# A change to a kernel

A Trainium2 kernel in Tile. Each change is traced through the code before it is run; then its result is given, and at the end why.

## The inputs

From the reference program:

~~~python
D_MODEL = 1024
BATCH = 1
SEQ = 1024
DEPTH = 1
DEC_BATCH = 1
DEC_SEQ = 64
PAST_LEN = 512
CHUNK = 64
Q_BLOCK = 128
EPS = 1e-6
MLA_HEADS = 4
Q_LORA = 384
KV_LORA = 256
QK_NOPE = 128
QK_ROPE = 64
QK_DIM = QK_NOPE + QK_ROPE
V_DIM = 128
ROPE_THETA = 10000.0
MLA_WIDTH = MLA_HEADS * V_DIM
GLA_HEADS = 4
GLA_DK = 64
GLA_DV = 128
GLA_GATE_RANK = 16
GLA_TAU = 16.0
GLA_WIDTH = GLA_HEADS * GLA_DV
MIX_WIDTH = MLA_WIDTH + GLA_WIDTH
IN_SPLITS = (Q_LORA, KV_LORA, QK_ROPE, GLA_HEADS * GLA_DK, GLA_HEADS * GLA_DK, GLA_WIDTH, GLA_GATE_RANK, GLA_WIDTH)
IN_COLS = Q_LORA + KV_LORA + QK_ROPE + 2 * GLA_HEADS * GLA_DK + GLA_WIDTH + GLA_GATE_RANK + GLA_WIDTH
D_FF = 4 * D_MODEL
kernel_name = 'hymba_mla_gla_adaln_stream_step'
_drawn_inputs = setup_inputs
def setup_inputs(seed: int = 0) -> dict:
    key = jax.random.key(seed)
    ks = jax.random.split(key, 28)
    def nrm(k, shape, s):
        return jax.random.normal(k, shape, jnp.float32) * s
    def gain(k, shape):
        return 1.0 + 0.02 * jax.random.normal(k, shape, jnp.float32)
    return {
        'x_prompt': nrm(ks[0], (BATCH, SEQ, D_MODEL), 1.0),
        'x_sample': nrm(ks[1], (DEC_BATCH, DEC_SEQ, D_MODEL), 1.0),
        'cache_mla_latent': nrm(ks[2], (DEPTH, DEC_BATCH, PAST_LEN, KV_LORA), 1.0),
        'cache_mla_krope': nrm(ks[3], (DEPTH, DEC_BATCH, PAST_LEN, QK_ROPE), 1.0),
        'state_gla': nrm(ks[4], (DEPTH, DEC_BATCH, GLA_HEADS, GLA_DK, GLA_DV), 1.0),
        'c_prompt': nrm(ks[5], (BATCH, D_MODEL), 1.0),
        'c_sample': nrm(ks[6], (DEC_BATCH, D_MODEL), 1.0),
        'w_ada': nrm(ks[7], (DEPTH, D_MODEL, 6 * D_MODEL), D_MODEL ** -0.5),
        'b_ada': nrm(ks[8], (DEPTH, 6 * D_MODEL), 0.02),
        'g_norm1': gain(ks[9], (DEPTH, D_MODEL)),
        'w_in': nrm(ks[10], (DEPTH, D_MODEL, IN_COLS), D_MODEL ** -0.5),
        'g_q_lora': gain(ks[11], (DEPTH, Q_LORA)),
        'w_uq': nrm(ks[12], (DEPTH, Q_LORA, MLA_HEADS * QK_DIM), Q_LORA ** -0.5),
        'g_kv_lora': gain(ks[13], (DEPTH, KV_LORA)),
        'w_ukv': nrm(ks[14], (DEPTH, KV_LORA, MLA_HEADS * (QK_NOPE + V_DIM)), KV_LORA ** -0.5),
        'g_q_head': gain(ks[15], (DEPTH, QK_DIM)),
        'g_k_head': gain(ks[16], (DEPTH, QK_DIM)),
        'w_gate_up': nrm(ks[17], (DEPTH, GLA_GATE_RANK, GLA_HEADS * GLA_DK), GLA_GATE_RANK ** -0.5),
        'b_gate_up': nrm(ks[18], (DEPTH, GLA_HEADS * GLA_DK), 0.1),
        'g_gla_out': gain(ks[19], (DEPTH, GLA_WIDTH)),
        'w_out': nrm(ks[20], (DEPTH, MIX_WIDTH, D_MODEL), MIX_WIDTH ** -0.5),
        'g_norm2': gain(ks[21], (DEPTH, D_MODEL)),
        'w_up': nrm(ks[22], (DEPTH, D_MODEL, D_FF), D_MODEL ** -0.5),
        'w_down': nrm(ks[23], (DEPTH, D_FF, D_MODEL), D_FF ** -0.5),
    }
def setup_inputs(seed=0):
    import zlib
    import numpy as np
    out = dict(_drawn_inputs(seed))
    spreads = {}
    factors = {'cache_mla_krope': 4.311,
     'g_norm1': 3.115,
     'g_q_lora': 24.199,
     'g_kv_lora': 7.148,
     'g_q_head': 25.071,
     'g_k_head': 23.158,
     'g_gla_out': 22.333,
     'g_norm2': 10.261}
    for name, (base, spread) in spreads.items():
        noise = np.random.default_rng([zlib.crc32(name.encode()), seed]).standard_normal(out[name].shape)
        drawn = base * np.exp(spread * noise) if base else spread * noise
        out[name] = __import__('jax').numpy.asarray(drawn.astype(out[name].dtype))
    for name, factor in factors.items():
        out[name] = (out[name] * factor).astype(out[name].dtype)
    return out
~~~

## The kernel

This version passes the check below. Parts that the changes do not touch are left out, as marked.

~~~python
from contextlib import ExitStack
import numpy as np
import concourse.bass as bass
import concourse.tile as tile
from concourse import mybir
from concourse.masks import make_identity
from concourse._compat import with_exitstack
F32 = mybir.dt.float32
F32R = mybir.dt.float32r
I32 = mybir.dt.int32
AF = mybir.ActivationFunctionType
ALU = mybir.AluOpType
# ... lines 13 to 15 left out
P = 128
D = 1024
# ... lines 18 to 26 left out
TILES = [(i * P, P) for i in range(8)] + [(SEQ, DEC)]
UNITS = [(0, 1), (2, 3), (4, 5), (6, 7), (8,)]
HT = TOK // 2
# ... lines 30 to 36 left out
def interleave(gens, rest=()):
# ... lines 38 to 41 left out
    while any(s not in rest for s in streams):
        able = [s for s in streams if s.cond is None or s.cond()]
# ... lines 44 to 57 left out
def layer(ctx: ExitStack, tc: tile.TileContext, I, O):
    nc = tc.nc
    ACT, DVE, POOL, PE, SP = nc.scalar, nc.vector, nc.gpsimd, nc.tensor, nc.sync
    const = ctx.enter_context(tc.tile_pool(reuse_waits="tile", name="const", bufs=1))
# ... lines 62 to 67 left out
    def tp_bank():
        return psT.tile([P, 512], F32, name="tp")
    def g_bank():
        return psG.tile([P, 512], F32, name="g")
    def mm3(out, ah, al, bh, bl, first, last, more=False):
        PE.matmul(out, lhsT=ah, rhs=bh, start=first, stop=False, skip_group_check=more)
        PE.matmul(out, lhsT=ah, rhs=bl, start=False, stop=False, skip_group_check=more)
        PE.matmul(out, lhsT=al, rhs=bh, start=False, stop=last, skip_group_check=more)
    def heads(ap):
        return ap.rearrange("p (h t) -> p h t", h=H)
    def split(hi, lo, src, eng):
        ACT.copy(hi, src)
        eng.tensor_tensor(out=lo, in0=src, in1=f32(hi), op=ALU.subtract)
    def sub(out, a, b, eng):
        eng.tensor_tensor(out=out, in0=a, in1=b, op=ALU.subtract)
    vs = const.tile([91, P], F32, name="vs")
    SP.dma_start(vs, I["vecs"])
    ident = const.tile([P, P], F32, name="ident")
    make_identity(nc, ident)
    mhalf = const.tile([P, 4], F32, name="mhalf")
    POOL.memset(mhalf, -0.5)
    scT = const.tile([P, KT, 32], F32, name="scT")
    POOL.memset(scT, 0.0)
    ones = const.tile([P, P], F32, name="ones")
    POOL.memset(ones, 1.0)
    def rstd(out, ss, n, w, inv, eps=EPS):
        POOL.tensor_scalar(out=out, in0=ss, scalar1=inv, scalar2=eps, op0=ALU.mult, op1=ALU.add)
        POOL.tensor_tensor(out=out, in0=out, in1=mhalf[:n, :w], op=ALU.pow)
    vT = const.tile([P, 91], F32, name="vT")
    pv = tp_bank()
    PE.transpose(pv[:, 0:91], vs, ident[:91, :91])
    DVE.tensor_copy(vT, pv[:, 0:91])
    cT, g1T, g2T, bT = vT[:, 0:16], vT[:, 16:24], vT[:, 24:32], vT[:, 32:80]
    gqlT, gkvT, gglT, gqhT, gkhT = vT[:, 80:83], vT[:, 83:85], vT[:, 85:89], vT[:, 89:90], vT[:, 90:91]
    tc.keep_in_program_order(ACT.activation(scT[:, :, 0:2], cT.rearrange("p (s k) -> p k s", s=2), AF.Silu))
    tc.keep_in_program_order(ACT.preload_act_table_set("natural_log_exp_and_others"))
    modT = const.tile([P, 6, KT, 2], F32, name="modT")
    G12 = const.tile([P, 2, KT, 2], F32, name="G12")
    kraw = const.tile([P, 13, 64], F32, name="kraw")
    mscq = const.tile([P, 9], F32, name="mscq")
    cq_d = dram.tile([P, 3, TOK], F32, name="cq_d")
    lat_d = dram.tile([P, 2, TOK], F32, name="lat_d")
    r_d = dram.tile([P, H, TOK], F32, name="r_d")
    mix_d = dram.tile([P, 8, TOK], F32, name="mix_d")
    u_d = dram.tile([7, 16, P, HT], F32, name="u_d")
    x2_d = dram.tile([P, 8, TOK], F32, name="x2_d")
    def mod_rows(m, k):
        return I["w_ada"][k * P:(k + 1) * P, m * D:(m + 1) * D]
    def mod_vec(m, wpool, tag, mpool, bank, ahead, was=None, after=3500):
        wait = 3500 if was is None else 1000
        was = dict(was or {})
        def load(k):
            was[k] = wpool.tile([P, D], F32, name=tag)
            SP.dma_start(was[k], mod_rows(m, k))
        for k in range(ahead):
            load(k)
        acc = None
        for k in range(KT):
            yield 0, wait, None
            wait = min(wait, after)
            if acc is None:
                acc = bank()
            for j in range(4):
                mm = PE.matmul(acc[32 * j:32 * j + 32, 0:256], lhsT=scT[:, k, :], rhs=was[k][:, 256 * j:256 * (j + 1)],
                               start=(k == 0), stop=(k == KT - 1), tile_position=(0, 32 * j))
                if not ahead:
                    tc.keep_in_program_order(mm)
            if k + ahead < KT and ahead:
                load(k + ahead)
            yield 500, 0, None
        ms = mpool.tile([P, 256], F32, name="lat", bufs=1)
        ACT.copy(ms, acc[:, 0:256])
        yield 0, 1000, None
        tp = tp_bank()
        for hf in range(2):
            PE.transpose(tp[:, hf * P:(hf + 1) * P], ms[:, hf * P:(hf + 1) * P], ident)
        src = tp[:, 0:256].rearrange("p (h j r) -> p j h r", h=2, r=32)[:, :, :, 0:2]
        bia = bT[:, 8 * m:8 * m + 8].rearrange("p (j h s) -> p j h s", h=2, s=1).broadcast_to([P, 4, 2, 2])
        DVE.tensor_tensor(out=modT[:, m].rearrange("p (j h) s -> p j h s", h=2), in0=src, in1=bia, op=ALU.add)
        if m in (1, 4):
            i, gT = (0, g1T) if m == 1 else (1, g2T)
            DVE.tensor_scalar(out=G12[:, i], in0=modT[:, m], scalar1=1.0, scalar2=None, op0=ALU.add)
            DVE.tensor_tensor(out=G12[:, i], in0=G12[:, i],
                              in1=gT.rearrange("p (k s) -> p k s", s=1).broadcast_to([P, KT, 2]), op=ALU.mult)
        yield 300, 0, None
    wctx = ctx.enter_context(ExitStack())
# ... lines 154 to 173 stand in the diff
            if u + 3 < len(units):
                load(u + 3)
            yield 0, 1500, None
        groups[key] = (wh, wl)
    done = set()
    def has(*keys):
        return lambda: all(k in done or k in groups for k in keys)
    hctx = ctx.enter_context(ExitStack())
    dp = hctx.enter_context(tc.tile_pool(reuse_waits="tile", name="dp", bufs=2, side="right"))
    hpool = hctx.enter_context(tc.tile_pool(reuse_waits="tile", name="hpool", bufs=1, side="right"))
    actx = ctx.enter_context(ExitStack())
    def attn_pool(name, bufs):
        return actx.enter_context(tc.tile_pool(reuse_waits="tile", name=name, bufs=bufs))
    gctx = ExitStack()
    gqkp = gctx.enter_context(tc.tile_pool(reuse_waits="tile", name="gqkp", bufs=1))
    ada = [hpool.tile([P, KT, D // 2], F32, name="ada", tag="hl"), gqkp.tile([P, KT, D // 2], F32, name="ada", tag="gqk")]
    h, gqk = {}, []
    def w_in_cols(a, b):
        return I["w_in"][:, a:b]
    GROUPS = [("A0", 704, 960), ("A1", 960, 1216), ("B1", 1480, 1744), ("B0", 1216, 1480), ("C0", 1744, 2000),
              ("C1", 2000, 2256), ("D1", 384, 704)]
    def loader():
        for j, (key, a, b) in enumerate(GROUPS):
            if j >= 2:
                yield from load_group(key, w_in_cols(a, b), 8, b - a, after=has("end " + GROUPS[j - 2][0]))
        yield from load_group("UK", I["w_ukv"], 2, 1024, step=1, after=has("end C1"))
        yield from load_group("UQ", I["w_uq"], 3, 768, step=1, after=has("end D1"))
    def columns(key, m, c0, cn):
        wh, wl = groups[key]
        ms = slice(P * m, P * m + P)
        ps = mm_bank()
        for kt in range(KT):
            mm3(ps[:, :cn], wh[:, kt, ms], wl[:, kt, ms], h["h"][:, kt, c0:c0 + cn], h["l"][:, kt, c0:c0 + cn],
                kt == 0, kt == KT - 1)
            yield 480, 0, None
        return ps[:, :cn]
    def rows(key, off, n, w):
        wh, wl = groups[key]
        ps = mm_bank()
        for kt in range(KT):
            mm3(ps[:n, :w], h["h"][:, kt, off:off + n], h["l"][:, kt, off:off + n], wh[:, kt, :w], wl[:, kt, :w],
                kt == 0, kt == KT - 1)
            yield w * 1.25, 0, None
        return ps[:n, :w]
    with ExitStack() as sctx:
        xp = sctx.enter_context(tc.tile_pool(reuse_waits="tile", name="xp0", bufs=1))
        hf = xp.tile([P, KT, TOK], F32, name="hf")
        bcs = {}
        def load_x(c):
            c0, cn = CHUNKS[c]
            for k in (0, 4):
                SP.dma_start(hf[:, k:k + 4, c0:c0 + cn],
                             I["x_T"][k * P:(k + 4) * P, c0:c0 + cn].rearrange("(k p) n -> p k n", p=P))
        def load_mod(hf):
            for k in range(0, KT, 2):
                SP.dma_start(ada[hf][:, k:k + 2], I["w_ada"][k * P:(k + 2) * P, D + 512 * hf:D + 512 * hf + 512]
                             .rearrange("(k p) n -> p k n", p=P))
        raw0 = sctx.enter_context(tc.tile_pool(reuse_waits="tile", name="raw0", bufs=1))
        first = {}
        def load_first(hf):
            for j in range(2):
                t = (raw0 if hf == j == 0 else rawp).tile([P, 4, 256], F32, name="raw")
                for u in (2 * hf, 2 * hf + 1):
                    first[j, u] = t[:, 2 * (u - 2 * hf):2 * (u - 2 * hf) + 2]
                    _, a, b = GROUPS[j]
                    SP.dma_start(first[j, u], w_in_cols(a, b)[2 * u * P:2 * u * P + 2 * P].rearrange("(k p) n -> p k n", p=P))
        def split_first(hf, j):
            for u in (2 * hf, 2 * hf + 1):
                wh, wl = groups[GROUPS[j][0]]
                hi, lo, raw = wh[:, 2 * u:2 * u + 2], wl[:, 2 * u:2 * u + 2], first.pop((j, u))
                mm = ACT.copy(hi, raw)
                m2 = DVE.tensor_tensor(out=lo, in0=raw, in1=f32(hi), op=ALU.subtract)
                if hf == 0:
                    tc.keep_in_program_order(mm)
                    tc.keep_in_program_order(m2)
            done.add(f"half {hf} {j}")
        def first_groups():
            yield 0, 1000, has("mod 1 1")
            for j in range(2):
                split_first(1, j)
                yield 0, 700, None
        def scales(c, between=None):
            c0, cn = CHUNKS[c]
            sq = xp.tile([P, KT, 384], F32, name="sq")
            for k in (0, 4):
                mm = ACT.activation(sq[:, k:k + 4, :cn], hf[:, k:k + 4, c0:c0 + cn], AF.Square)
                if c == 0:
                    tc.keep_in_program_order(mm)
            yield 600, 1000, None
            for a, n in ((0, 2), (0, 1), (4, 2), (4, 1)) if c == 0 else ((0, 4), (0, 2), (0, 1)):
                mm = DVE.tensor_tensor(out=sq[:, a:a + n, :cn], in0=sq[:, a:a + n, :cn],
                                       in1=sq[:, a + n:a + 2 * n, :cn], op=ALU.add)
                if c == 0:
                    tc.keep_in_program_order(mm)
            yield 300, 1500 if c == 0 else 3000, None
            blocks = [(o, min(P, cn - o)) for o in range(0, cn, P)]
            pm = tp_bank()
            halves = (0, 4) if c == 0 else (0,)
            for j, (o, n) in enumerate(blocks):
                for k in halves:
                    mm = PE.matmul(pm[:n, j:j + 1], lhsT=sq[:, k, o:o + n], rhs=ones[:, 0:1], start=(k == 0),
                                   stop=(k == halves[-1]))
                    if c == 0:
                        tc.keep_in_program_order(mm)
            st = xp.tile([P, 3], F32, name="st", bufs=2)
            def pin(mm):
                if c == 0:
                    tc.keep_in_program_order(mm)
# ... lines 282 to 285 left out
            dg = xp.tile([P, 3, P], F32, name="dg")
            for j, (o, n) in enumerate(blocks):
                DVE.tensor_scalar(out=dg[:n, j, :n], in0=ident[:n, :n], scalar1=st[:n, j:j + 1], scalar2=None, op0=ALU.mult)
            yield 0, 1500 if c == 0 else 2000, None
            bcs[c] = g_bank()
            for j, (o, n) in enumerate(blocks):
                mm = PE.matmul(bcs[c][:, o:o + n], lhsT=ones[:n, :], rhs=dg[:n, j, :n], start=True, stop=True)
# ... lines 293 to 302 left out
        def normed(c):
            c0, cn = CHUNKS[c]
            bc = bcs.pop(c)
            for k in range(KT):
                yield 600, 0, has(f"mod 1 {k // 4}")
# ... lines 308 to 316 left out
        def start():
# ... lines 318 to 324 left out
            acc = g_bank()
            for j in range(2):
                groups[GROUPS[j][0]] = [wp.tile([P, 8, 256], F32R, name=n) for n in ("wh", "wl")]
# ... lines 328 to 336 left out
            yield 0, 0, has("mod 1 0")
# ... lines 338 to 349 left out
        def scale_rows(hf, acc, ks):
            for k in ks:
                for j in range(4):
                    mm = PE.matmul(acc[32 * j:32 * j + 32, 0:P], lhsT=scT[:, k, :], rhs=ada[hf][:, k, P * j:P * j + P],
# ... lines 354 to 356 left out
        def scale_end(hf, acc):
# ... lines 358 to 361 left out
            tp = tp_bank()
            mm = PE.transpose(tp[:, 0:P], ms, ident)
# ... lines 364 to 375 left out
        def scale():
            yield 0, 0, has("mod 1 0")
            acc = g_bank()
# ... lines 379 to 384 left out
        def shifts():
            yield 0, 1000, has("half 1 1", "h 1")
            load_x(2)
            yield from mod_vec(0, rawp, "raw", dp, mm_bank, 3, after=1500)
            sh = modT[:, 0]
            split(h["h"][:, :, TOK:], h["l"][:, :, TOK:], sh, DVE)
            done.add("shift")
            for c in range(3):
                c0, cn = CHUNKS[c]
                yield 2000, 0, has(f"qk {c}")
# ... lines 395 to 417 left out
        def qk():
            c0, cn = CHUNKS[0]
            banks = [(2 * g + m, g, m, mm_bank()[:, :cn]) for g in range(2) for m in range(2)]
            for hf in range(2):
                for i, g, m, ps in banks:
                    yield 0, 0, has(f"half {hf} {g}", f"h 0 {hf}")
                    wh, wl = groups[f"A{g}"]
                    ms = slice(P * m, P * m + P)
                    for kt in range(4 * hf, 4 * hf + 4):
                        mm3(ps, wh[:, kt, ms], wl[:, kt, ms], h["h"][:, kt, c0:c0 + cn], h["l"][:, kt, c0:c0 + cn],
                            kt == 0, kt == KT - 1)
                        yield 480, 0, None
                    if hf:
                        for a, b in pieces(c0, c0 + cn):
                            ACT.activation(qk_place((i + 2) % 4, a, b), ps[:, a - c0:b - c0], AF.Copy,
                                           scale=0.125 if g == 0 else 1.0)
            done.add("qk 0")
            for c, (c0, cn) in list(enumerate(CHUNKS))[1:]:
                for g in range(2):
                    yield 600, 1000, has(f"A{g}", f"h {c}", *(["shift"] if c == 2 else []))
                    scale = 0.125 if g == 0 else 1.0
                    for m in range(2):
                        ps = yield from columns(f"A{g}", m, c0, cn + (2 if c == 2 else 0))
                        r = 2 * (1 - g) + m
                        if c < 2:
                            for a, b in pieces(c0, c0 + cn):
                                ACT.activation(qk_place(r, a, b), ps[:, a - c0:b - c0], AF.Copy, scale=scale)
                            continue
                        add = xp.tile([P, 2], F32, name="add", bufs=2)
                        DVE.tensor_scalar(out=add, in0=ps[:, cn:], scalar1=scale, scalar2=None, op0=ALU.mult)
                        for s, a, b in spans(c):
                            ACT.activation(qk_place(r, a, b), ps[:, a - c0:b - c0], AF.Identity,
                                           bias=add[:, s:s + 1], scale=scale)
                        old = qk_place(r, 0, c0)
                        DVE.tensor_scalar(out=old, in0=old, scalar1=add[:, 0:1], scalar2=None, op0=ALU.add)
                    if c == 2:
                        done.add(f"end A{g}")
                done.add(f"qk {c}")
        weights = Stream(loader())
        interleave([start(), scale(), first_groups(), weights, shifts(), qk()], rest=(weights,))
    gqk = gqk[0]
    with gctx:
        big = gctx.enter_context(tc.tile_pool(reuse_waits="tile", name="big", bufs=1))
        gw = gctx.enter_context(tc.tile_pool(reuse_waits="tile", name="gw", bufs=2))
        sm = gctx.enter_context(tc.tile_pool(reuse_waits="tile", name="smg", bufs=2))
        gkv_bc = dp.tile([P, 256], F32, name="gkv_bc", bufs=1)
        past = {}
# ... lines 465 to 467 left out
        load_past(0, dp.tile([P, 256], F32, name="past", bufs=1))
# ... lines 469 to 480 left out
        indi = big.tile([P, 2], F32, name="indi")
        ACT.dma_start(indi, I["gla_ind"])
# ... lines 483 to 489 left out
        def main():
            yield 0, 0, has("B1")
            for c in range(3):
# ... lines 493 to 495 left out
                for part in (tl[:2], tl[2:]) if c < 2 else (tl,):
                    for i, off, n in part:
                        ps = yield from rows("B1", off, n, 264)
                        gvs[i] = gw.tile([P, 512], F32, name="gv", bufs=7)
                        gl = sm.tile([P, 16], F32, name="gl")
                        DVE.tensor_copy(gl[:n], ps[:, 248:264])
                        ACT.copy(gvs[i][:n, 264:512], ps[:, 0:248])
                        tp = tp_bank()
                        PE.transpose(tp[0:16, 0:n], gl[:n], ident[:n, :n])
                        DVE.tensor_copy(glr[0:16, off - c0:off - c0 + n], tp[0:16, 0:n])
                    t0, tn = part[0][1], sum(n for _, _, n in part)
                    for p in range(2):
                        z = g_bank()
                        PE.matmul(z[:, :tn], lhsT=wg[:, p * P:(p + 1) * P], rhs=glr[:, t0 - c0:t0 - c0 + tn],
# ... lines 510 to 512 left out
                        ACT.activation(a[:, :tn], a[:, :tn], AF.Exp, scale=-1.0)
# ... lines 514 to 520 left out
                for i, off, n in tl:
                    yield 0, 0, has("B0")
# ... lines 523 to 525 left out
            done.update(("end B0", "end B1"))
        def gate_cols():
            for g in range(2):
                yield 2000, 0, has(f"C{g}")
# ... lines 530 to 535 left out
                done.add(f"end C{g}")
        def latents():
            yield 2000, 0, has("D1")
            for i in (8, 0, 1, 2, 3, 4, 5, 6, 7):
# ... lines 540 to 556 left out
                while len(tails) > (0 if i == 7 else 1):
                    j, o2, n2, c2 = tails.pop(0)
                    tp = tp_bank()
                    for b in range(2):
                        PE.transpose(tp[:, b * P:b * P + n2], c2[:n2, b * P:(b + 1) * P], ident[:n2, :n2])
                    cl = dp.tile([P, 2, P], F32, name="cl", bufs=1)
                    for b in range(2):
                        ACT.activation(cl[:, b, :n2], tp[:, b * P:b * P + n2], AF.Copy, scale=gkvT[:, b:b + 1])
# ... lines 565 to 567 left out
            done.add("end D1")
        tails = []
        def gla():
            tails = []
            def begin(u):
                off, n = TILES[UNITS[u][0]]
                nt = len(UNITS[u])
                w = nt * n
# ... lines 576 to 578 left out
                def prep(hf):
# ... lines 580 to 584 left out
                    for r in range(2):
                        ACT.activation(dv[:, :, r], dv[:, :, r], AF.Exp, scale=(2 * r - 1) / 16.0)
                    kv = gqk[:, 4 * off:4 * off + 2 * (2 * w + hf)].rearrange("p (g z) -> p g z", g=2)[:, :, 0:2 * w]
                    DVE.tensor_tensor(out=dv, in0=dv, in1=kv.rearrange("p g (x s h) -> p s x g h", s=2, h=hf)[:, 0], op=ALU.mult)
                    return d
                pr = gw.tile([P, 2, 2 * P], F32, name="pr", bufs=1)
                DVE.tensor_tensor(out=pr[:, :, :w], in0=q, in1=k, op=ALU.mult)
                halves = [64 >> lv for lv in range(7) if 2 * (64 >> lv) <= n]
                ready = [prep(halves[0])]
                be = sm.tile([P, 2, 2], F32, name="be")
                DVE.tensor_scalar(out=be[:, :, :nt], in0=b.rearrange("p c (a t) -> p c a t", t=n)[:, :, :, n - 1],
                                  scalar1=1.0 / 16, scalar2=None, op0=ALU.mult)
                E1 = gw.tile([P, 2, 2 * P], F32, name="E1")
                ACT.activation(E1[:, :, :w], b, AF.Exp, scale=1.0 / 16)
                kk = gw.tile([P, 2, 2 * P], F32, name="kk", bufs=1)
                for p in range(2):
                    for a in range(nt):
                        ACT.activation(kk[:, p, n * a:n * a + n], b[:, p, n * a:n * a + n], AF.Exp, bias=be[:, p, a:a + 1],
                                       scale=-1.0 / 16)
                return q, k, prep, pr, halves, ready, E1, kk
            def state(i, n, a, E1, kt_, sb_old, sb_new):
                gv = gvs[i]
                sp = g_bank()
                for p in range(2):
                    PE.matmul(sp[:, 256 * p:256 * p + 256], lhsT=kt_[:n, P * p:P * p + P],
                              rhs=gv[:n, 256 * p:256 * p + 256], start=True, stop=True)
                for p in range(2):
                    for j in range(2):
                        ps, cs = slice(64 * j, 64 * j + 64), slice(P * j, P * j + P)
                        src = sp[ps, 256 * p + P * j:256 * p + P * j + P]
                        if i == 0:
                            ACT.copy(sb_new[ps, p, cs], src)
                        else:
                            DVE.scalar_tensor_tensor(out=sb_new[ps, p, cs], in0=sb_old[ps, p, cs],
                                                     scalar=E1[ps, p, n * a + n - 1:n * a + n], in1=src,
                                                     op0=ALU.mult, op1=ALU.add)
                if i >= 7:
                    dst = O["st_s"] if i == 8 else O["st_p"]
                    for p in range(2):
                        for j in range(2):
                            SP.dma_start(dst[2 * p + j], sb_new[64 * j:64 * j + 64, p, P * j:P * j + P])
            def out(i, n, a, qe, ST, sb_old):
                gv = gvs[i]
                o = mm_bank()
                for p in range(2):
                    if i != 0:
                        PE.matmul(o[:n, 256 * p:256 * p + 256], lhsT=qe[:, p, n * a:n * a + n], rhs=sb_old[:, p, :],
                                  start=True, stop=False)
                    for j in range(2):
                        hd = 2 * p + j
                        PE.matmul(o[:n, P * hd:P * hd + P], lhsT=ST[:n, a, hd, :n], rhs=gv[:n, P * hd:P * hd + P],
                                  start=(i == 0), stop=(i == 0 or j == 1))
                og = gw.tile([P, 512], F32, name="og", bufs=2)
                s4 = sm.tile([P, 8], F32, name="s4")
                for hd in range(H):
                    ACT.activation(og[:n, P * hd:P * hd + P], o[:n, P * hd:P * hd + P], AF.Square,
                                   accum_out=s4[:n, hd:hd + 1])
                rstd(s4[:n, 4:8], s4[:n, 0:4], n, 4, 1.0 / P)
                DVE.tensor_tensor(out=heads(og)[:n], in0=heads(o)[:n],
                                  in1=s4[:n, 4:8].rearrange("p (h t) -> p h t", t=1).broadcast_to([n, H, P]), op=ALU.mult)
                tails.append((TILES[i][0], n, og))
            def tail():
                off, n, og = tails.pop(0)
                tp = tp_bank()
                for hd in range(H):
                    PE.transpose(tp[:, P * hd:P * hd + n], og[:n, P * hd:P * hd + P], ident[:n, :n])
                mo = gw.tile([P, H, P], F32, name="mog", bufs=1)
                for hd in range(H):
                    ACT.activation(mo[:, hd, :n], tp[:, P * hd:P * hd + n], AF.Copy, scale=gglT[:, hd:hd + 1])
                SP.dma_start(mix_d[:, 4:8, off:off + n], mo[:, :, :n])
            def can(u):
                return has(*(f"gates {i}" for i in UNITS[u]))
            begun = None
            for u, tl in enumerate(UNITS):
                n, nt = TILES[tl[0]][1], len(tl)
                w = n * nt
                if begun is None:
                    yield 0, 500, can(u)
                    begun = begin(u)
                    yield 0, 2500, None
# ... lines 665 to 678 stand in the diff
                if len(ready) == 1:
                    ready.append(prep(halves[1]))
                kts = []
                yield 300, 1000, None
                for lv, hf in enumerate(halves):
                    d, nb = ready.pop(0), n // (2 * hf)
                    if lv + 2 < len(halves):
                        ready.append(prep(halves[lv + 2]))
                    elif begun is None:
                        if u + 1 < len(UNITS) and can(u + 1)():
                            begun = begin(u + 1)
                    else:
                        begun[5].append(begun[2](begun[4][1]))
                    sc = [(mm_bank if lv % 2 else g_bank)()[:, 0:2 * nt * (n // 2)].rearrange("p (a c t) -> p a c t", a=nt, c=2)
                          for j in range(2)]
                    dv = d.rearrange("p (c a x r h) -> p c a x r h", c=2, a=nt, r=2, h=hf)
                    for a in range(nt):
                        for p in range(2):
                            for j in range(2):
                                rs = slice(64 * j, 64 * j + 64)
                                PE.matmul(sc[j][:n, a, p].rearrange("p (b h) -> p b h", h=hf),
                                          lhsT=d[rs, w * p + n * a:w * p + n * a + n],
                                          rhs=dv[rs, p, a, :, 1], start=True, stop=True)
                    for j in range(2):
                        src = sc[j][:n].rearrange("p a c (b h) -> p (a c) b h", h=hf)
                        to = ST[:n, 0:nt].rearrange("p a (c j) t -> p j (a c) t", j=2)[:, j][:, :, :n] \
                            .rearrange("p g (b r h) -> p r g b h", r=2, h=hf)[:, 1]
                        if nb == 1:
                            ACT.copy(to[:hf], src[:hf])
                        else:
                            mlv = 6 - (hf.bit_length() - 1)
                            DVE.copy_predicated(to, masks[:n, mlv, :n // 2].rearrange("p (o b h) -> p o b h", o=1, h=hf)
                                                .broadcast_to([n, 2 * nt, nb, hf]), src)
                    yield 600, 2200, None
                    if lv < nt:
                        tp = tp_bank()
                        for p in range(2):
                            PE.transpose(tp[:n, P * p:P * p + P], kk[:, p, n * lv:n * lv + n], ident)
                        kts.append(gw.tile([P, 256], F32, name="kt_", bufs=2))
                        ACT.copy(kts[lv][:n], tp[:n, 0:256])
                    if lv == 2:
                        i = tl[0]
                        yield 0, 0, has(f"v {i}")
                        olds = (SBk[2], SBk[1]) if i == 8 else (SBk[i % 2], SBk[(i + 1) % 2])
                        state(i, n, 0, E1, kts[0], *olds)
                    if lv >= 3 and tails:
                        tail()
                for a, i in enumerate(tl):
                    yield 0, 0, has(f"v {i}")
                    out(i, n, a, qe, ST, olds[a])
                    yield 850, 300, None
                if nt == 2:
                    state(tl[1], n, 1, E1, kts[1], olds[1], olds[0])
                done.update(f"gla {i}" for i in tl)
            yield 0, 3000, None
            while tails:
                tail()
            done.add("gla out")
        def gates():
            yield 0, 2000, has("end C1", "gla out")
            for i, (off, n) in enumerate(TILES):
                r, mx = (gw.tile([P, 512], F32, name="gv", bufs=7) for _ in range(2))
                SP.dma_start(heads(r)[:, :, :n], r_d[:, :, off:off + n])
                SP.dma_start(heads(mx)[:, :, :n], mix_d[:, 4:8, off:off + n])
                yield 0, 1000, None
                r, mx = (heads(t)[:, :, :n] for t in (r, mx))
                ACT.activation(r, r, AF.Silu)
                (DVE if i % 2 else DVE).tensor_tensor(out=r, in0=r, in1=mx, op=ALU.mult)
                SP.dma_start(mix_d[:, 4:8, off:off + n], r)
        lats = Stream(latents())
        interleave([weights, gla(), main(), gate_cols(), gates(), lats], rest=(weights, lats))
    awb = attn_pool("awb", 1)
    kvA = attn_pool("kvA", 1)
    kw = attn_pool("kw", 2)
    SP.dma_start(kraw[:, 8:12], I["cache_mla_krope"].rearrange("(t p) d -> p t d", p=P))
    tabk = awb.tile([P, 8, 2, 64], F32, name="tabk")
    grow = awb.tile([P, 2, 64], F32, name="grow")
    epsq = awb.tile([P, 9], F32, name="epsq")
    SP.dma_start(grow[:, 0], I["g_q_head"][:, P:192].broadcast_to([P, 64]))
    ACT.dma_start(grow[:, 1], I["g_k_head"][:, P:192].broadcast_to([P, 64]))
# ... lines 759 to 761 left out
        DVE.tensor_tensor(out=t, in0=t, in1=grow[:, w:w + 1].broadcast_to([P, 16, 64]), op=ALU.mult)
# ... lines 763 to 770 left out
    def get_T(pool, src, nb, off, n, tag):
        raw = pool.tile([P, nb, P], F32, name=tag, bufs=2)
        SP.dma_start(raw[:, :, :n], src[:, :, off:off + n])
# ... lines 774 to 778 left out
        DVE.tensor_tensor(out=cl[:, :, :n], in0=raw[:, :, :n], in1=f32(ch[:, :, :n]), op=ALU.subtract)
        return ch, cl
    def keys_values(lh, ll, ki, tab, n, kv, slot):
# ... lines 782 to 788 left out
        DVE.tensor_tensor(out=a[:n, 0], in0=kraw[:n, ki], in1=tabk[:n, tab, 0], op=ALU.mult)
        DVE.tensor_tensor(out=t_[:n, 0], in0=kraw[:n, ki], in1=tabk[:n, tab, 1], op=ALU.mult)
        DVE.tensor_tensor(out=R[:n, 0, :, 0:32], in0=a[:n, :, 0:32].broadcast_to([n, 2, 32]),
                          in1=t_[:n, :, 32:64].broadcast_to([n, 2, 32]), op=ALU.subtract)
        DVE.tensor_tensor(out=R[:n, 0, :, 32:64], in0=a[:n, :, 32:64].broadcast_to([n, 2, 32]),
                          in1=t_[:n, :, 0:32].broadcast_to([n, 2, 32]), op=ALU.add)
        kr = kw.tile([P, H, P], F32, name="krt", bufs=1)
        for g in range(2):
            pk = g_bank()
# ... lines 798 to 809 left out
        DVE.tensor_tensor(out=kn[:n], in0=kn[:n], in1=rs, op=ALU.mult)
        DVE.tensor_tensor(out=kr[:n], in0=R[:n].rearrange("p t d c -> p t (d c)").broadcast_to([n, H, P]),
                           in1=rs, op=ALU.mult)
        cs = slice(P * slot, P * slot + n)
        yield 0, 4500, None
        tp = heads(tp_bank())
        for hd in range(H):
            PE.transpose(tp[:, hd, :n], kn[:n, hd], ident[:n, :n])
        ACT.activation(kv.kh[:, :, cs], tp[:, :, :n], AF.Copy, scale=gkhT)
        DVE.scalar_tensor_tensor(out=kv.kl[:, :, cs], in0=tp[:, :, :n], scalar=gkhT, in1=f32(kv.kh[:, :, cs]),
                                 op0=ALU.mult, op1=ALU.subtract)
        yield 450, 800, None
        tp = heads(tp_bank())
        for hd in range(H):
            PE.transpose(tp[:, hd, :n], kr[:n, hd], ident[:n, :n])
        ACT.copy(kv.kr[:, :, cs], tp[:, :, :n])
        DVE.tensor_tensor(out=kv.kr[64:P, :, cs], in0=tp[64:P, :, :n], in1=f32(kv.kr[64:P, :, cs]), op=ALU.subtract)
        yield 450, 600, None
    qts = {}
    def queries(i, ch, cl_, n, tab):
# ... lines 830 to 833 left out
        for g in range(2):
            pq = g_bank()
# ... lines 836 to 848 left out
        DVE.tensor_tensor(out=a[:n], in0=qn[:n, :, P:192], in1=cs, op=ALU.mult)
        DVE.tensor_tensor(out=t_[:n], in0=qn[:n, :, P:192], in1=sn, op=ALU.mult)
        def half(t, o):
            return t[:n, :, o:o + 32].rearrange("p h (o c) -> p h o c", o=1).broadcast_to([n, H, 2, 32])
        DVE.tensor_tensor(out=qr[:n, :, :, 0:32], in0=half(a, 0), in1=half(t_, 32), op=ALU.subtract)
        DVE.tensor_tensor(out=qr[:n, :, :, 32:64], in0=half(a, 32), in1=half(t_, 0), op=ALU.add)
# ... lines 855 to 862 left out
        tp = heads(tp_bank())
        for hd in range(H):
            PE.transpose(tp[:, hd, :n], qn[:n, hd, 0:P], ident[:n, :n])
        ACT.activation(qh[:, :, :n], tp[:, :, :n], AF.Copy, scale=gqhT)
        DVE.scalar_tensor_tensor(out=ql[:, :, :n], in0=tp[:, :, :n], scalar=gqhT, in1=f32(qh[:, :, :n]),
                                 op0=ALU.mult, op1=ALU.subtract)
        yield 0, 800, None
        tp = heads(tp_bank())
        for hd in range(H):
            PE.transpose(tp[:, hd, :n], qr[:n, hd].rearrange("p d c -> p (d c)"), ident[:n, :n])
        ACT.copy(qrh[:, :, :n], tp[:, :, :n])
        DVE.tensor_tensor(out=qrl[:, :, :n], in0=tp[:, :, :n], in1=f32(qrh[:, :, :n]), op=ALU.subtract)
# ... lines 875 to 877 left out
    def attend(i, hd, n, off, kvs, nkeys, masked):
# ... lines 879 to 882 left out
        for c in range(nch):
# ... lines 884 to 887 left out
            for j, (x, y) in enumerate(((qh, kv.kh), (qh, kv.kl), (ql, kv.kh), (qrh, kv.kr), (qrl, kv.kr))):
                PE.matmul(sp[:n, :w], lhsT=x[:, hd, :n], rhs=y[:, hd, :w], start=(j == 0), stop=(j == 4))
# ... lines 890 to 895 left out
        DVE.scalar_tensor_tensor(out=st[:n, 2:3], in0=st[:n, 0:1], scalar=-1.0, in1=rq[:n, 4 + hd:5 + hd],
                                 op0=ALU.mult, op1=ALU.mult)
        pr = [aw.tile([P, 512], F32, name="prob", bufs=4) for c in range(nch)]
        for c, (sp, w) in enumerate(banks):
            ACT.activation(pr[c][:n, :w], sp[:n, :w], AF.Exp, bias=st[:n, 2:3], scale=rq[:n, 4 + hd:5 + hd],
# ... lines 901 to 906 left out
        op = g_bank()
        nkt = (nkeys + P - 1) // P
        prev = None
        def pv(args):
            pt, k0, kn_ = args
            for k in range(kn_):
                kt = k0 + k
                kw = min(P, nkeys - P * kt)
                PE.matmul(op[:n, 0:P], lhsT=pt[:kw, k, :n], rhs=kvs[kt // 4].v[:kw, kt % 4, hd],
                          start=(kt == 0), stop=(kt == nkt - 1))
        for k0 in range(0, nkt, 4):
            kn_ = min(4, nkt - k0)
            tp = heads(tp_bank())
            pt = aw.tile([P, 4, P], F32, name="pt", bufs=3)
            full = 0
            for k in range(kn_):
                kw = min(P, nkeys - P * (k0 + k))
                PE.transpose(tp[:kw, k, :n], pr[k0 // 4][:n, P * k:P * k + kw], ident[:n, :n])
# ... lines 925 to 930 left out
            if prev is not None:
# ... lines 932 to 938 left out
        ACT.activation(mos[i][:n, hd], op[:n, 0:P], AF.Copy, scale=st[:n, 6:7])
# ... lines 940 to 946 left out
    def past_keys():
# ... lines 948 to 951 left out
        for t in range(4):
            lt = past[t]
            yield 600, 0, has("UK")
            tp = tp_bank()
            for b in range(2):
                PE.transpose(tp[:, b * P:(b + 1) * P], lt[:, b * P:(b + 1) * P], ident)
# ... lines 958 to 960 left out
                load_past(3, dp.tile([P, 256], F32, name="past", bufs=1))
# ... lines 962 to 967 left out
    def new_keys(i):
        off, n = TILES[i]
        yield 0, 0, has(f"lat {i}")
# ... lines 971 to 987 left out
    def queries_stream():
        for w, i in enumerate(ORDER):
            off, n = TILES[i]
            yield 0, 0, has("UQ")
# ... lines 992 to 996 left out
            for hd in range(H):
                units.append((i, hd))
        qctx.close()
        done.add("proj end")
    def worker():
        while True:
            yield 0, 0, lambda: units or "proj end" in done
            if not units:
                return
            i, hd = units.pop(0)
# ... lines 1007 to 1010 left out
            if i == 8:
                yield from attend(i, hd, n, off, [kvS[0], kvN[0]], PAST + DEC, False)
            else:
                yield from attend(i, hd, n, off, kvs, off + P, True)
            state["done"][i] = state["done"].get(i, 0) + 1
            if state["done"][i] == H:
                yield 0, 700, None
                tp = heads(tp_bank())
                for hd in range(H):
                    PE.transpose(tp[:, hd, :n], mos[i][:n, hd], ident[:n, :n])
# ... lines 1021 to 1031 left out
            raws[m] = rawp.tile([P, KT, P], F32, name="raw")
# ... lines 1033 to 1050 left out
    def wo_early():
        yield 0, 0, has("proj end", "mods")
        yield from wo_loader(range(5), lambda: [wp.tile([P, 20, P], F32R, name=n) for n in ("wh", "wl")])
    HW = HT // 2
    mixh, early = [], []
    def mix_pair():
        return [mixh[0].tile([P, 8, HW], F32R, name=f"m{x}0") for x in "hl"]
    def out_early():
        yield 1000, 0, has("wo 4")
        mixh.append(wctx.enter_context(tc.tile_pool(reuse_waits="tile", name="mixh", bufs=1, side="right")))
# ... lines 1061 to 1065 left out
            t = rawp.tile([P, kn, HW], F32, name="raw")
# ... lines 1067 to 1072 left out
        for m in range(4):
# ... lines 1074 to 1080 left out
            early.append(po)
    def mods():
        for m in (2, 4, 3, 5):
            yield 500, 0, lambda: state["banks"] < 4 and has("UQ")()
# ... lines 1085 to 1088 left out
    def query_latents():
        for g in range(3):
            yield from load_group(f"Q{g}", w_in_cols(P * g, P * g + P), 8, P, step=4, pool=qp,
                                  after=None if g < 2 else has("end Q0"))
    def query_main():
        pend = None
        def sums(g, c, cn, sq):
            pm = g_bank()
            for j in range((cn + P - 1) // P):
                n = min(P, cn - P * j)
                PE.matmul(pm[:n, j:j + 1], lhsT=sq[:, P * j:P * j + n], rhs=ones[:, 0:1], start=True, stop=True)
# ... lines 1100 to 1105 left out
        for g in range(3):
            yield 2000, 0, has(f"Q{g}")
            for c in (2, 0, 1):
                c0, cn = CHUNKS[c]
                ps = yield from columns(f"Q{g}", 0, c0, cn)
                if pend is not None:
# ... lines 1112 to 1119 left out
            done.add(f"end Q{g}")
        sums(*pend)
    with tc.tile_pool(reuse_waits="tile", name="qp", bufs=2) as qp:
# ... lines 1123 to 1126 left out
    DVE.tensor_scalar(out=epsq[:, 0:8], in0=mscq[:, 0:8], scalar1=EPS / 384.0, scalar2=EPS * EPS, op0=ALU.mult, op1=ALU.add)
    DVE.tensor_scalar(out=epsq[:DEC, 8:9], in0=mscq[:DEC, 8:9], scalar1=EPS / 384.0, scalar2=EPS * EPS,
                      op0=ALU.mult, op1=ALU.add)
# ... lines 1130 to 1151 left out
        DVE.tensor_tensor(out=X[21][:, :, hs], in0=X[21][:, :, hs], in1=X[22][:, :, hs], op=ALU.add)
        sub(X[12][:, :, hs], X[12][:, :, hs], X[22][:, :, hs], DVE)
        DVE.tensor_tensor(out=X[12][:, :, hs], in0=X[12][:, :, hs], in1=X[11][:, :, hs], op=ALU.add)
    with ExitStack() as octx:
        ow = octx.enter_context(tc.tile_pool(reuse_waits="tile", name="ow", bufs=1))
        nw = octx.enter_context(tc.tile_pool(reuse_waits="tile", name="nw", bufs=2))
        xw = octx.enter_context(tc.tile_pool(reuse_waits="tile", name="xw", bufs=2))
        WORDER = (0, 2, 1, 3)
# ... lines 1160 to 1164 left out
        def main():
# ... lines 1166 to 1179 left out
            for w, c in enumerate(WORDER):
# ... lines 1181 to 1192 left out
                for m in range(8):
                    yield 600, 0, has(f"wo {m}")
                    if w == 0 and m < len(early):
                        po = early[m]
                    else:
                        po = (g_bank if w == 0 and m < 6 else mm_bank)()[:, 0:HW]
# ... lines 1199 to 1215 left out
        def norm2():
            for c in WORDER:
                h, hs, parts = place(c)
                end = c == WORDER[-1]
                yield 0, 0, has("up" if end else f"x2 {c}")
# ... lines 1221 to 1223 left out
                pm = tp_bank()
                for j, (o, n) in enumerate(blocks):
                    PE.matmul(pm[:n, j:j + 1], lhsT=acc[:, o:o + n], rhs=ones[:, 0:1], start=True, stop=True)
                st = last[:, 272:275] if end else nw.tile([P, 3], F32, name="st")
# ... lines 1228 to 1230 left out
                dg = last[:, 288:672].rearrange("p (j t) -> p j t", j=3) if end else nw.tile([P, 3, P], F32, name="dg", bufs=1)
                for j, (o, n) in enumerate(blocks):
                    DVE.tensor_scalar(out=dg[:n, j, :n], in0=ident[:n, :n], scalar1=st[:n, j:j + 1], scalar2=None, op0=ALU.mult)
                yield 0, 3000, None
                bc = tp_bank()
                for j, (o, n) in enumerate(blocks):
                    PE.matmul(bc[:, o:o + n], lhsT=ones[:n, :], rhs=dg[:n, j, :n], start=True, stop=True)
# ... lines 1238 to 1250 left out
                elif not end:
# ... lines 1252 to 1258 left out
    def bank():
        rr[0] += 1
        return (mm_bank, mm_bank, mm_bank, mm_bank, tp_bank, tp_bank, g_bank, g_bank)[rr[0] % 8]()
    with ExitStack() as uctx:
        def pool(name, bufs):
            return uctx.enter_context(tc.tile_pool(reuse_waits="tile", name=name, bufs=bufs))
        def operand(ap_, arr, j):
            arr[j] = ap_.tile([P, 4, HT], F32R, name=f"{'ah' if arr is AH else 'al'}{j}")
# ... lines 1267 to 1276 left out
        slots = [(ap_.tile([P, 4, P], F32R, name=f"wh{n}"), ap_.tile([P, 4, P], F32R, name=f"wl{n}")) for n in (6, 7)]
# ... lines 1278 to 1286 left out
        def tokens():
# ... lines 1288 to 1303 left out
            yield 0, 500, has("third 1", "norm2")
# ... lines 1305 to 1319 left out
        slots = [(wq.tile([P, 4, P], F32R, name=f"wh{n}"), wq.tile([P, 4, P], F32R, name=f"wl{n}")) for n in range(6)] + slots
        turn, held = [], {}
        def weights():
            raws = {}
            def put(j, i, src, eng):
                n = (turn[-1] + 1) % len(slots) if turn else 0
                turn.append(n)
                if n in held:
                    yield 0, 0, has(held[n])
                held[n] = f"p {j} {i}"
                split(*slots[n], src, eng)
# ... lines 1331 to 1363 left out
            yield 0, 600, has("tokens 2 0")
            a, b = rest(0), rest(1)
            for j, r in ((0, a), (1, b)):
                step = next(r)
                while f"third {j}" not in done:
                    yield step
                    step = next(r)
            yield 0, 0, has("tokens 6 1")
            yield from a
            yield from b
            for j in range(2, 16):
                yield 0, 0, has(f"u {j - 2}")
# ... lines 1376 to 1384 left out
        def up():
            def product(j, i, h):
                yield 300, 0, lambda: i in warr.get(j, ()) and (i < 2 or f"tokens {i} {h}" in done)
                wh, wl = warr[j][i]
# ... lines 1389 to 1391 left out
                elif i == 5:
                    side[j, h] = g_bank()[:, 0:HT // 2]
                b = ((g_bank if j < 2 else tp_bank)()[:, 0:HT // 2] if i == 1 else side[j, h] if i > 4 else
                     chain[j, h])
                for k in range(4):
                    mm3(b, wh[:, k], wl[:, k], AH[i][:, k, hs], AL[i][:, k, hs], k == 0 and i in (0, 1, 5), k == 3,
# ... lines 1398 to 1402 left out
                def relu2(n, place, on_act):
# ... lines 1404 to 1409 left out
                    if place is not None:
# ... lines 1411 to 1464 left out
        def split_set(i, j, o, w):
            wh, wl, uh, ul = o[:, 0:512], o[:, 512:D], o[:, D:D + HT], o[:, D + HT:]
            split(wh, wl, w, DVE)
            split(uh, ul, ru.pop((i, j)), DVE)
            sets[i, j] = wh, wl, uh, ul
        def ahead():
            yield 0, 0, has("p 15 0")
# ... lines 1472 to 1475 left out
            yield 0, 3000, has("p 15 1")
# ... lines 1477 to 1482 left out
    with ExitStack() as dctx:
        PRODUCTS = (0, 2, 3, 6, 1, 5, 4)
        STEPS = [(i, j) for i in PRODUCTS for j in range(16)]
        def pool(name, bufs=1):
            return dctx.enter_context(tc.tile_pool(reuse_waits="tile", name=name, bufs=bufs))
# ... lines 1488 to 1503 left out
        ADDS = {0: ("11", False), 2: ("12", False), 3: ("22", False), 6: ("21", True), 1: ("22", True), 5: ("12", True),
# ... lines 1505 to 1507 left out
        def loads():
# ... lines 1509 to 1514 left out
            for (i, j), what in (((0, 1), (11, 2)), ((0, 4), (11, 3)), ((0, 5), (12, 0)), ((0, 6), (22, 0)), ((0, 7), "11"),
# ... lines 1516 to 1519 left out
                yield 0, 0, has(f"dn {i} {j}")
# ... lines 1521 to 1529 left out
        def operands():
            n_u = 4
            part = {}
            for n, (i, j) in enumerate(STEPS):
# ... lines 1534 to 1538 left out
                if n >= 4:
                    yield 0, 600, has("dn %d %d" % STEPS[n - 4])
# ... lines 1541 to 1578 left out
        def part(banks, i, j, m, h):
            if (m, h) not in banks:
                banks[m, h] = bank()[:, 0:HW]
            wh, wl, uh, ul = sets[i, j]
            ms, hs = slice(m * P, m * P + P), HALVES[h]
            first = i in (0, 1, 4)
            mm3(banks[m, h], wh[:, ms], wl[:, ms], uh[:, hs], ul[:, hs], first and j == 0, j == 15, not first)
        def out(i, m, h, b):
            c, end = ADDS[i]
# ... lines 1588 to 1597 left out
            elif h and end:
# ... lines 1599 to 1629 left out
    arrays, I, O = {}, {}, {}
# ... lines 1631 to 1642 left out
        I[name] = nc.dram_tensor("in_" + name, a.shape, mybir.dt.from_np(a.dtype), kind="ExternalInput").ap()
# ... lines 1644 to 1653 left out
~~~

## The check

Each version is built for the chip and then run in the instruction-level simulator with its race detector on. The run must end, and the outputs must be finite and agree with the reference within bounds. A version can fail by a data race, a semaphore race, a deadlock, NaN or inf, wrong values, a read of memory that it has not written, or a refusal by the build. The simulator fills memory that was never written with NaN and refuses most reads of bytes that still belong to an earlier tile. Tile gives a tile its slot at its first write; tiles of one tag take their slots in the order in which the code first writes them, while other ready work may be reordered; a deadlock over slots is found when the kernel is built. The race detector takes semaphore waits and drains, with what follows from them, as order. Queue order serves between TensorE's matmuls and transposes, except in the row-tile case below; on another engine it does not order a compute instruction's write after an earlier compute instruction's read, whatever the distance. It also counts as data races, when nothing orders them, two engines on one PSUM bank and 32-partition quadrant, reads included; two matmuls from different row tiles of one tiling mode into one bank and quadrant; and two Pool instructions in which different Q7 cores both read or both write the same 16 partitions, the cores being counted from each operand's start partition. A wait on an engine's compute instruction covers its earlier compute instructions. Most reads of SBUF or PSUM bytes last written under another tensor's name are refused, padding included.

## Change 1, to the kernel above

~~~diff
--- before.py
+++ after.py
@@ -154,20 +154,22 @@
     wp = wctx.enter_context(tc.tile_pool(reuse_waits="tile", name="wp", bufs=2, side="right"))
     rawp = wctx.enter_context(tc.tile_pool(reuse_waits="tile", name="rawp", bufs=3, side="right"))
     groups = {}
-    def load_group(key, src, nk, n, step=2, after=None, pool=None):
-        if after is not None:
-            yield 300, 0, after
-        wh = (pool or wp).tile([P, nk, n], F32R, name="wh")
-        wl = (pool or wp).tile([P, nk, n], F32R, name="wl")
+    def load_group(key, src, nk, n, step=2, after=None, pool=None, early=None):
         units = [(k, min(step, nk - k)) for k in range(0, nk, step)]
         raws = {}
         def load(u):
             k, kn = units[u]
             raws[u] = rawp.tile([P, kn, n], F32, name="raw")
             SP.dma_start(raws[u], src[k * P:(k + kn) * P].rearrange("(k p) n -> p k n", p=P))
+        if early is not None:
+            yield 300, 0, early
         for u in range(min(3, len(units))):
             load(u)
         yield 0, 4000, None
+        if after is not None:
+            yield 0, 0, after
+        wh = (pool or wp).tile([P, nk, n], F32R, name="wh")
+        wl = (pool or wp).tile([P, nk, n], F32R, name="wl")
         for u, (k, kn) in enumerate(units):
             ACT.copy(wh[:, k:k + kn], raws[u])
             sub(wl[:, k:k + kn], raws[u], f32(wh[:, k:k + kn]), DVE)
@@ -665,14 +667,16 @@
                 q, k, prep, pr, halves, ready, E1, kk = begun
                 begun = None
                 ST = gw.tile([P, 2, H, P], F32, name="ST")
+                dq = tp_bank()
                 for a in range(nt):
-                    dq = g_bank()
                     for p in range(2):
-                        PE.matmul(dq[:n, 2 * p:2 * p + 2], lhsT=pr[:, p, n * a:n * a + n], rhs=indi, start=True, stop=True)
-                    dg = sm.tile([P, 4], F32, name="dg")
-                    DVE.tensor_copy(dg[:n], dq[:n, 0:4])
+                        PE.matmul(dq[:n, 4 * a + 2 * p:4 * a + 2 * p + 2], lhsT=pr[:, p, n * a:n * a + n], rhs=indi,
+                                  start=True, stop=True)
+                dg = sm.tile([P, 8], F32, name="dg")
+                DVE.tensor_copy(dg[:n, 0:4 * nt], dq[:n, 0:4 * nt])
+                for a in range(nt):
                     for hd in range(H):
-                        ACT.activation(ST[:n, a, hd, :n], ident[:n, :n], AF.Copy, scale=dg[:n, hd:hd + 1])
+                        ACT.activation(ST[:n, a, hd, :n], ident[:n, :n], AF.Copy, scale=dg[:n, 4 * a + hd:4 * a + hd + 1])
                 DVE.tensor_tensor(out=kk[:, :, :w], in0=kk[:, :, :w], in1=k, op=ALU.mult)
                 qe = gw.tile([P, 2, 2 * P], F32, name="qe", bufs=1)
                 DVE.tensor_tensor(out=qe[:, :, :w], in0=q, in1=E1[:, :, :w], op=ALU.mult)
~~~

### Trace

1. Inventory.
   - Hunk 1, `load_group`: new argument `early=None`. The `after` wait and the `wh`/`wl` tiles (tags `wh`, `wl`, pool `wp`, 2 slots) move below the first up to three `load(u)` calls. Those calls write `raw` tiles (pool `rawp`, 3 slots) by SP DMA.
   - Hunk 2, GLA diagonal: `dq` moves from one `g_bank()` per `a` to one `tp_bank()` holding columns 4a+2p. `dg` grows from [P, 4] to [P, 8], one DVE copy replaces up to two, and the ACT scale reads column 4a+hd.

2. Which callers gate the early loads? `loader()` calls `load_group(key, w_in_cols(a, b), 8, b - a, after=has("end " + GROUPS[j - 2][0]))` and passes no `early`. The UK and UQ calls pass none either, and neither does `query_latents`. With `early` None, `yield 300, 0, early` is skipped. The first three raw loads therefore run as soon as the generator reaches the group.
   - The first group is j=2, "B1". n = 264 and `step=2` over 8 rows give `units` = (0,2),(2,2),(4,2),(6,2), so `load(0..2)` writes three `raw` tiles.
   - Before the change, the first action was the wait for "end A0", and the pool was untouched until then.

3. Who else uses tag `raw` of `rawp` in that first interleave?
   - `load_first`: `(raw0 if hf == j == 0 else rawp).tile(..., name="raw")` takes three `rawp` tiles, for (0,1), (1,0) and (1,1).
   - `shifts()`: `mod_vec(0, rawp, "raw", dp, mm_bank, 3, after=1500)` takes eight tiles. Three are loaded ahead, then `load(k + ahead)` follows after each k.

4. In what code order do B1's three tiles and the eight mod tiles come?
   - `interleave([start(), scale(), first_groups(), weights, shifts(), qk()], ...)` starts all streams with `weights` ahead of `shifts`. The picker's lines are left out.
   - The printed filter is `s.cond is None or s.cond()`. `loader()` reaches its loads with no condition in front of them.
   - `shifts` first yields `0, 1000, has("half 1 1", "h 1")`. That needs both first groups split and chunk 1 normed, many yields later.
   - On any order the printed conditions suggest, B1's raws are written before the mod tiles.

5. Can the three B1 raws be freed while they wait?
   - Their only readers are `ACT.copy(wh[:, k:k + kn], raws[u])` and the `sub` behind it. Those are now emitted after `yield 0, 0, after`, that is, after "end A0".
   - "end A0" is added in `qk()` at `if c == 2: done.add(f"end A{g}")`.
   - The c=2 trip starts with `has(f"A{g}", f"h {c}", *(["shift"] if c == 2 else []))`, so it needs "shift".
   - "shift" is added only after `yield from mod_vec(...)` and `split(h["h"][:, :, TOK:], ..., sh, DVE)`.
   - At trace time this is no cycle, because `mod_vec` merely emits instructions and goes on. Tracing reaches "end A0" and emits the copies.

6. Is it a cycle for the slots? Slots of `rawp` tag `raw`, after the `load_first` tiles are released: B1 u0, u1 and u2 fill all three. The mod tiles k=0, 1, 2 come next in tag order.
   - The DMA into mod tile k=0 needs B1 u0's slot, which needs `ACT.copy(wh, raws[0])` and its `sub` finished.
   - That copy is the first write of B1's `wh`. Tag `wh` has `bufs=2`, and A0 and A1 hold both slots from `start()` (`groups[GROUPS[j][0]] = [wp.tile([P, 8, 256], F32R, name=n) for n in ("wh", "wl")]`). B1's `wh` therefore needs A0's slot.
   - A0's slot is free only after its last reader, the c=2 `columns("A0", m, c0, cn + 2)`.
   - Those matmuls read `h["h"][:, kt, c0:c0 + cn + 2]`. The last two columns, from TOK on, are written by `split(..., sh, DVE)` from `modT[:, 0]`.
   - `modT[:, 0]` comes from `acc`, whose matmuls read `rhs=was[k]`, the mod tiles.
   - The mod tiles wait for the slots of B1's raws, so the ring closes: mod raw slot, B1 copy, A0 slot, A0 c=2 matmuls, shift, mod raw.

7. Could reordering of ready work open the ring? Every link is a slot or a data dependency, not a queue position, and tiles of one tag take first writes in code order. The mod tiles cannot overtake B1's. If the picker put the loader's first trip before some `load_first` tiles, those tiles would wait on B1's copies, which wait on A0, whose split needs those same tiles: the same ring, met sooner. If it fell amid the eight mod loads, the remaining mod loads would close it again. Only a loader held back past all eight mod loads would escape, and no printed condition holds it.

8. Does the old order show why this was free of the ring? In the old text the raws were emitted after "end A0". The mod tiles' loads had then already been emitted, so those tiles come ahead of B1's in tag order.

9. Later groups, briefly. Once past B1, B0's raws sit waiting for "end A1", then C0's for "end B1". In the GLA interleave the printed streams take no other `rawp` tile, so no second ring appears there from the printed lines. The raw tile for n=264 takes 2·264·4 = 2112 bytes, below the 4096 of [P, 1024], so the slot size is unchanged.

10. Hunk 2: are the columns right? For nt=2, a=1, p=1 the matmul writes columns 6:8 and the copy takes 0:8. For nt=1 (u=4, n=64) it writes 0:4 and copies 0:4. The ACT read of column 4a+hd peaks at 7. Every `dg` column read is written, on the same n partitions.

11. Does `start=True` four times in one bank hurt? Per the Trainium skill's PSUM page, `first_mm` clears bits over the bank and quadrants, not data. Each matmul here is a complete group over its own columns, so nothing later accumulates. TensorE writes then one DVE read of the tile is a dependency that Tile orders, and `dq` has no reader after the copy.

12. Is the extra `tp_bank` held across another `tp` need? `dq` is filled from `pr` and `indi`, then copied at once. `dg` depends on no later `tp` tile, so the slot frees without a ring. The DVE copy reads one PSUM input and writes SBUF, which is legal.

13. Weighing. Hunk 2 closes. Hunk 1 leaves three `raw` slots held by B1 behind a condition that depends on `mod_vec` getting those same slots. The cycle does not depend on timing once B1's raws precede the mod tiles, which steps 2 and 4 indicate. The left-out picker lines are the only uncertainty. The forecast is a slot deadlock found at build, before any value is computed.

Verdict before the run: it deadlocks (chance of passing: 5 in 100).

### Result

The version deadlocked.

~~~text
DeadlockException: Deadlock detected!
Tile wh_779 (needed by I-781, InstTensorCopy from kernel.py::174) is waiting for a slot of tag 'wh' (without tag= or offset=, a tile's tag is its name) of pool 'wp' (bufs=2); all of that tag's slots are held by wh_157, wh_159.
Tile raw_459 (needed by I-460, InstDMACopy from kernel.py::121) is waiting for a slot of tag 'raw' (without tag= or offset=, a tile's tag is its name) of pool 'rawp' (bufs=3); all of that tag's slots are held by raw_144, raw_146, raw_148.
Tile past_3236 (needed by I-3237, InstDMACopy from kernel.py::469) is waiting for a slot of tag 'past' (without tag= or offset=, a tile's tag is its name) of pool 'dp' (bufs=1); all of that tag's slots are held by past_901.
If the tiles on a line above must be live at the same time, raise bufs= for their tag or give some of them another tag.
  line 1650, in kernel: with tile.TileContext(nc) as tc:
~~~

## Trying a fix

Step 6's ring: wh_779 is B1's, blocked by A0/A1's wh_157 and wh_159; raw_459 is the `mod_vec` load, blocked by B1's raw_144, raw_146, raw_148; past_3236 likely follows. Step 2's missing `early` must be "shift". UQ's preload likely risks a similar ring through `query_latents`: gate it too.

~~~diff
--- before.py
+++ after.py
@@ -198,7 +198,7 @@
         for j, (key, a, b) in enumerate(GROUPS):
             if j >= 2:
-                yield from load_group(key, w_in_cols(a, b), 8, b - a, after=has("end " + GROUPS[j - 2][0]))
+                yield from load_group(key, w_in_cols(a, b), 8, b - a, early=has("shift"), after=has("end " + GROUPS[j - 2][0]))
         yield from load_group("UK", I["w_ukv"], 2, 1024, step=1, after=has("end C1"))
-        yield from load_group("UQ", I["w_uq"], 3, 768, step=1, after=has("end D1"))
+        yield from load_group("UQ", I["w_uq"], 3, 768, step=1, early=has("end D1"), after=has("end D1"))
     def columns(key, m, c0, cn):
         wh, wl = groups[key]
~~~

All eight mod tiles now precede B1's raws in tag order, so A0 and A1 can finish without B1's slots; B1 through UK still load ahead of their weight slots. UQ again follows D1's last products. Slot counts and sizes stay. Remaining risks are Q2's two raws held for Q0 among left-out streams, and a fault in the single `dq` bank that the deadlock hid. A pass is likely. Chance of passing: 80 in 100.

The patched version passed the check.

The run confirms that holding B1's loads behind "shift" cures the ring; the patched version was not run on a chip. "must be" is too strong: another condition met after the eight mod loads, and not waiting on B1, would serve.

The UQ gate guesses at left-out lines, and no run tested it alone. It adds order that the message does not ask for, and gives up UQ's loads ahead of "end D1".

## Why change 1 failed

The deciding rule comes from the section on the check and from the held slots in the message: tiles of one tag are first written in code order, and a slot is held until its readers are done.

Before the change, the wait on "end A0" stood in front of B1's `load(u)` calls. By then the `mod_vec` call in `shifts()` had written all eight of its `raw` tiles, so none of them could queue behind B1's.

On a chip. The build stops while the instructions are being ordered, so no program exists and nothing reaches a chip.

The trace in hindsight. The forecast was right, and step 6 decided it. Step 6 quotes the `tile()` calls in `start()` for A0's and A1's hold on the `wh` slots; a slot is taken at the first write, here in `split_first`, which leaves the ring as it is. The result settles step 4, whose order rested on left-out picker lines: B1's tiles did come before the mod tiles. Step 7's alternative orders were not run; its way out, a loader held back past all eight mod loads, is what the patched version builds.

Step 9's claim covers the GLA interleave only. The pass agrees with it for B0 to UK, but the patched version gates UQ again, so it says nothing of UQ's early loads. Step 2's "the pool was untouched until then" holds only of the loader, since `load_first` and `mod_vec` also write `rawp` tiles before "end A0". The hunk 2 steps, 10 to 12, agree with the patched version, which keeps that hunk; no run tested it alone.

To carry over. When loads are moved ahead of a wait, check which later tiles of the same pool tag the awaited work itself needs, and whether the early tiles' readers need a slot that this work frees or data that it makes.
